# A change to a kernel

A Trainium2 kernel in raw Bass. Each change is traced through the code before it is run; then its result is given, and at the end why.

## The inputs

From the reference program:

~~~python
D_MODEL = 2048
BATCH = 1
SEQ = 512
DEPTH = 2
D_MIX = D_MODEL
SSD_WIDTH = D_MIX // 2
SSD_HEAD_DIM = 64
SSD_HEADS = SSD_WIDTH // SSD_HEAD_DIM
SSD_GROUPS = 2
SSD_STATE = 128
SSD_CONV = 4
SSD_CHUNK = 128
SSD_CONV_DIM = SSD_WIDTH + 2 * SSD_GROUPS * SSD_STATE
CFM_WIDTH = D_MIX // 4
CFM_KERNEL = 31
ATT_WIDTH = D_MIX // 4
ATT_HEAD_DIM = 64
ATT_V_DIM = 2 * ATT_HEAD_DIM
ATT_HEADS = ATT_WIDTH // ATT_V_DIM
Q_BLOCK = 128
ROPE_THETA = 10000.0
EPS = 1e-6
SPLIT_SIZES = (
    SSD_WIDTH,
    SSD_CONV_DIM,
    SSD_HEADS,
    CFM_WIDTH,
    CFM_WIDTH,
    CFM_WIDTH,
    ATT_HEADS * 2 * ATT_HEAD_DIM,
    ATT_HEADS * 2 * ATT_HEAD_DIM,
    ATT_HEADS * ATT_V_DIM,
    ATT_WIDTH,
)
D_IN = 6160
DEPTH_2 = 1
PLE_DIM = 256
ATT_HEADS_2 = 16
ATT_HD = 64
ATT_W = ATT_HEADS_2 * ATT_HD
ROT_DIM = ATT_HD // 4
ROPE_THETA_2 = 500000.0
DILATION_CFG = ((128, 1), (512, 4), (2048, 16))
HG_HEADS = 8
HG_DK = 128
HG_DV = 128
HG_W = HG_HEADS * HG_DV
HG_CHUNK = 64
def setup_inputs(seed=0):
    out = dict(first_inputs(seed))
    for name, value in second_inputs(seed + 1).items():
        if name != "x":
            out[name + "_2"] = value
    return out
def setup_inputs(seed=0):
    import zlib
    import numpy as np
    out = dict(_drawn_inputs(seed))
    spreads = {}
    factors = {'norm_w': 3.254,
     'ssd_conv_b': 3.446,
     'ssd_norm_w': 5.198,
     'cfm_conv_b': 8.0,
     'cfm_ln_w': 8.0,
     'cfm_ln_b': 8.0,
     'att_q_norm_w': 8.0,
     'att_k_norm_w': 8.0,
     'att_lambda_q1': 2.686,
     'att_lambda_k1': 4.326,
     'att_lambda_q2': 5.711,
     'att_lambda_k2': 8.0,
     'att_subln_w': 8.0,
     'lb_fwd_2': 64.0,
     'lb_bwd_2': 64.0,
     'ssd_d': 8.0,
     'g_pre_2': 5.572,
     'g_post_2': 8.0,
     'g_hg_2': 8.0,
     'g_ple_2': 7.817}
    for name, (base, spread) in spreads.items():
        noise = np.random.default_rng([zlib.crc32(name.encode()), seed]).standard_normal(out[name].shape)
        drawn = base * np.exp(spread * noise) if base else spread * noise
        out[name] = __import__('jax').numpy.asarray(drawn.astype(out[name].dtype))
    for name, factor in factors.items():
        out[name] = (out[name] * factor).astype(out[name].dtype)
    return out
~~~

## The kernel

This version passes the check below. Parts that the changes do not touch are left out, as marked.

~~~python
import math
from contextlib import ExitStack
import numpy as np
import concourse.bass as bass
from concourse import mybir
F32 = mybir.dt.float32
F32R = mybir.dt.float32r
I32 = mybir.dt.int32
ALU = mybir.AluOpType
ACT = mybir.ActivationFunctionType
AX = mybir.AxisListType
P = 128
T = 512
D = 2048
KT = D // P
NC = T // P
DEPTH = 2
EPS = 1e-6
SSD_W, SSD_H, SSD_HD = 1024, 16, 64
# ... lines 20 to 28 left out
def _columns(spec):
    at, out = 0, {}
    for name, n in spec:
        out[name] = at
        at += n
    return out, at
PAR1, NPAR1 = _columns([
# ... lines 36 to 42 stand in the diff
NLEV = 6 * 4 * 32
LEVELS = (16, 8, 4, 2, 1, 0)
TWO_PI = 2.0 * math.pi
LOG_FLOOR = -64.0 * math.log(2.0)
PI_PARTS = (6.28125, 0.00193023681640625, 5.066394805908203e-06)
PI_PARTS = PI_PARTS + (TWO_PI - sum(PI_PARTS),)
class Signal:
    def __init__(self, sem, when, step):
        self.sem, self.step, self.value, self.when = sem, step, 0, when
    def inc(self, *event):
        self.value += self.step
        if event:
            self.when[event] = self.value
        return self.sem, self.step
    def mark(self, *event):
        self.when[event] = self.value
    def at(self, *event):
        return self.sem, self.when.get(event, 1)
    def now(self):
        return self.sem, self.value
# ... lines 63 to 65 left out
class Signals:
    def __init__(self, ctx, nc, when):
        def signal(name, step=1):
            return Signal(ctx.enter_context(nc.semaphore(f"s_{name}")), when.setdefault(name, {}), step)
        self.unit, self.pe, self.act, self.dve = signal("unit"), signal("pe"), signal("act"), signal("dve")
        self.hi, self.lo = signal("hi"), signal("lo")
        self.piece = [[signal(f"piece{b}{n}", 16) for n in range(PIECES)] for b in range(2)]
# ... lines 73 to 81 stand in the diff
    if h == 3:
        return [("az", l, 1), ("az", l, 2), ("az", l, 3)]
    return [("k", l, h + 1), ("v", l, h + 1), ("q", l, h + 2) if h < 2 else ("az", l, 0)]
def band_after(i):
    return ([(n, 2, i + 1) for n in ("bq", "bk", "bv", "bg")] if i < 7
# ... lines 87 to 89 left out
def _numbered():
    names = []
    for l in range(DEPTH):
# ... lines 93 to 100 left out
            names += att_after(l, h)
        names += [("wo", l, j) for j in range(KT)]
    for i in range(8):
        names += [(n, 2, i) for n in ("bq", "bk", "bv", "bg")]
# ... lines 105 to 111 stand in the diff
FIRST = {l: [("bc", l, v) for v in range(4)] for l in range(DEPTH)}
FIRST[2] = [(n, 2, 0) for n in ("bq", "bk", "bv", "bg")]
UNSCALED = [name for names in FIRST.values() for name in names]
BY_DVE = frozenset(u for name, u in UNIT.items() if (name[0] == "wo" and name[1] < DEPTH) or name in UNSCALED)
def _banks():
    bank, last, held = {}, {}, {}
    for name, u in UNIT.items():
# ... lines 119 to 124 left out
        elif name in UNSCALED and FIRST[l].index(name) >= 2:
            b = {2: 4, 3: 2}[FIRST[l].index(name)]
        bank[u], last[u], held[b] = b, held.get(b), u
# ... lines 128 to 138 left out
PIECES = 4
PIECE = KT * P // PIECES
CS16 = [slice(k * P, (k + 1) * P) for k in range(KT)]
M31 = CFM_K - 1
CS = [slice(c * P, (c + 1) * P) for c in range(NC)]
# ... lines 144 to 146 left out
def par2(m, name, j=0, n=1):
    return m.par2[:, PAR2[name] + j:PAR2[name] + j + n]
def gain(m, stage):
    return par1(m, "norm_w", 0, KT) if stage < DEPTH else par2(m, "g_pre", 0, KT)
def cols(t, table, name, n):
    return t[:, table[name]:table[name] + n]
def chunks(ap):
    return ap.rearrange("p (c n) -> p c n", n=P)
def flat(ap):
    return ap.rearrange("p a n -> p (a n)")
# ... lines 157 to 160 left out
        self.nc, self.at = nc, (nc.sbuf_base + 31) // 32 * 32
        big = self.tile
        self.xT = big("xT", [P, KT, T])
        self.y = self.xT
        self.h_hi, self.h_lo = big("h_hi", [P, KT, T], F32R), big("h_lo", [P, KT, T], F32R)
        self.w_raw = [big(f"w_raw{b}", [P, KT * P]) for b in range(2)]
        self.w_hi = [big(f"w_hi{b}", [P, KT * P], F32R) for b in range(2)]
        self.w_lo = [big(f"w_lo{b}", [P, KT * P], F32R) for b in range(2)]
        self.con = big("con", [P, NCON])
        self.ident, self.ones, self.tri = (cols(self.con, CON, n, P) for n in ("ident", "ones", "tri"))
        self.pick = cols(self.con, CON, "pick", SSD_H)
        self.sumsq, self.newton = big("sumsq", [P, T]), big("newton", [P, T])
        self.raw_m = [big(f"raw{n}", [P, MARGIN + T]) for n in range(5)]
        self.raw = [r[:, MARGIN:] for r in self.raw_m]
        self.par1, self.par2 = big("par1", [P, NPAR1]), big("par2", [P, NPAR2])
        self.rs_ssd = big("rs_ssd", [P, T])
        self.lqk, self.lam = big("lqk", [P, 2]), big("lam", [P, 4])
        self.lb, self.one_lb, self.less_lb = (big(n, [P, 2, 8]) for n in ("lb", "one_lb", "less_lb"))
        self.bank = [ctx.enter_context(nc.psum_tensor(f"bank{b}", [P, T], F32)) for b in range(8)]
        self.base = self.at
        self.at = SBUF_END - 4 * NCON1
# ... lines 182 to 186 left out
        self.rec, self.last = Recurrent(self), Last(self)
# ... lines 188 to 195 left out
        self.at = self.base
# ... lines 197 to 199 left out
        self.sq = [m.bank[b] for b in (4, 5, 6, 7)]
# ... lines 201 to 204 left out
        self.rs, self.tmp, self.root = m.rs_ssd, m.raw[4], m.bank[6]
# ... lines 206 to 217 left out
        m.at = m.norm.end
# ... lines 219 to 222 left out
        self.parts = m.raw[3]
# ... lines 224 to 230 left out
        self.mu, self.rs, self.tmp = t("mu"), t("rs"), t("tmp")
# ... lines 232 to 240 left out
        m.at = m.cfm.uc_end
        self.wT = [t(f"wT{b}", [P, NC, P]) for b in range(2)]
        m.at = m.cfm.end
# ... lines 244 to 252 left out
        self.sq = [m.bank[2 + b] for b in range(2)]
# ... lines 254 to 260 left out
        m.at = m.norm.end
# ... lines 262 to 269 left out
class Recurrent:
    def __init__(self, m):
# ... lines 272 to 277 left out
        m.at = m.band.low_end
        self.gx = t("gx", [P, 2, T])
        assert m.at <= m.norm.end
        m.at = m.norm.end
# ... lines 282 to 287 left out
        self.diag = weights[:, :].rearrange("p (c n) -> p c n", n=T + P)
        assert m.at >= m.band.end
        self.cum, self.gz = t("cum", [P, 2, NC, P + 1]), t("gz")
class Last:
# ... lines 292 to 315 stand in the diff
    t, bank = nc.tensor, m.bank
    pe, act, dve = s.pe, s.act, s.dve
    def leave(*name):
        pe.mark("fence", *name)
    def begin(u):
        if LAST[u] is not None:
            t.wait_ge(*(dve if LAST[u] in BY_DVE else act).at("evac", LAST[u]))
    def tiles(u, lo, hi):
        b = u % 2
        for k in range(lo, hi):
            if k % (KT // PIECES) == 0:
                t.wait_ge(*s.lo.at(u, k // (KT // PIECES)))
# ... lines 328 to 333 left out
    def unit(name, part=0, parts=1):
        u, size = UNIT[name], KT // parts
        if part == 0:
            begin(u)
        tiles(u, part * size, part * size + size)
# ... lines 339 to 341 left out
    def behind(names, stage, lo, hi, free=None):
        us = [UNIT[name] for name in names]
        if lo == 0:
            for u in us:
                begin(u)
        for k in range(lo, hi):
            if stage is not None:
                t.wait_ge(*dve.at("h_lo", stage, k))
            for u in us:
                mm = tiles(u, k, k + 1)
            if k < KT - 1 and (free is not None or k % 4 == 3):
                mm.then_inc(*pe.inc("free", free, k))
            if k < KT - 1 and k % 4 == 3:
                pe.mark("piece", us[0], k // 4)
    def mean_square(*name):
        t.matmul(bank[2][:, :], m.ones, m.sumsq[:, :], start=True, stop=True).then_inc(*pe.inc("ms", *name))
    def first_pair():
        behind(FIRST[0][0:2], ("raw", 0), 0, KT)
    def norm(stage):
        behind(FIRST[stage][0:2], ("raw", stage), 0, 4)
        t.wait_ge(*dve.at("sumsq", stage - 1, KT - 1))
        mean_square("norm", stage)
        behind(FIRST[stage][0:2], ("raw", stage), 4, KT)
    def ssd(l):
        q = m.ssd
        t.wait_ge(*s.wd.at(l))
        for k in range(0, KT, 4):
            if l == 0 and k == 8:
                t.wait_ge(*s.con.at("con"))
                t.wait_ge(*dve.at("sumsq", "x", KT - 1))
# ... lines 372 to 377 left out
        t.wait_ge(*dve.at("ms", "norm", l))
        behind(FIRST[l][2:4], None, 0, 2, l)
        t.wait_ge(*act.at("dt_parts", l))
        t.matmul(bank[3][0:SSD_H, :], m.pick, q.parts[:, :], start=True, stop=True).then_inc(*pe.inc("dt", l))
        behind(FIRST[l][2:4], None, 2, 4, l)
        t.wait_ge(*dve.at("lqk", l))
        t.matmul(bank[5][:, 0:2], m.ones[0:64, :], m.lqk[0:64, :], start=True, stop=True).then_inc(*pe.inc("lam", l))
# ... lines 385 to 511 left out
    def attention(l):
# ... lines 513 to 524 left out
        def turn(h, qb):
            n = 4 * h + qb
            ps = (bank[3], bank[7])[qb % 2]
# ... lines 528 to 677 left out
    def recurrent():
# ... lines 679 to 722 left out
        def finish(j):
            t.wait_ge(*act.at("osq", 3, j))
            t.matmul(bank[7][:, :], m.ones, q.th[0][:, :], start=True, stop=True).then_inc(*pe.inc("ms", "rec", j))
        def freeing(name, part):
# ... lines 727 to 730 left out
            mm.then_inc(*pe.inc("read", 2, part))
# ... lines 732 to 756 left out
        gate, pair = ("hg", 2, 7), (("wo", 2, 0), ("wo", 2, 1))
        def keep_running(n):
            spare = bank[BANK[UNIT["hg", 2, 6]]]
            t.wait_ge(*act.at("evac", UNIT["hg", 2, 6]))
# ... lines 761 to 779 left out
        behind(pair, ("out", 2), 0, 4)
        combine(7)
        behind(pair, ("out", 2), 4, 6)
        finish(7)
        behind(pair, ("out", 2), 6, KT)
# ... lines 785 to 849 stand in the diff
            norm(l)
        ssd(l)
        conformer(l)
        attention(l)
# ... lines 854 to 858 left out
def scalar_engine(nc, io, m, s):
    a, bank = nc.scalar, m.bank
# ... lines 861 to 865 left out
    def evac(name, dst):
# ... lines 867 to 869 left out
        a.activation(dst, bank[BANK[u]][:, :], ACT.Copy).then_inc(*act.inc("evac", u))
    def rstd(dst, tmp, *name):
        a.wait_ge(*dve.at("ms", *name))
        a.wait_ge(*act.now())
        a.activation(dst, tmp, ACT.Abs_reciprocal_sqrt).then_inc(*act.inc("rs", *name))
    def silu_parts(src, half, th, *name):
        a.wait_ge(*act.now())
        a.activation(half, src, ACT.Copy, scale=0.5).then_inc(*act.inc())
        a.wait_ge(*act.now())
        a.activation(th, src, ACT.Tanh, scale=0.5).then_inc(*act.inc("silu", *name))
    def keep_x(stage, j):
        if j % 4 == 3:
            at = slice(j - 3, j + 1)
            a.dma_start(io["xs"][at, :, :].rearrange("a p n -> p a n"), m.xT[:, at, :]).then_inc(*s.xs.inc("x", stage))
    def fetch_x(stage):
        for n in range(4):
            at = slice(4 * n, 4 * n + 4)
            a.wait_ge(*dve.at("h_lo", ("out", stage), 4 * n + 3))
            kept = io["x"] if stage == 0 else io["xs"]
            a.dma_start(m.xT[:, at, :], kept[at, :, :].rearrange("a p n -> p a n")).then_inc(*s.xr[n].inc(stage))
    def round_y(stage, lo, hi):
        a.wait_ge(*act.now())
        a.activation(flat(m.h_hi[:, lo:hi, :]), flat(m.y[:, lo:hi, :]), ACT.Copy).then_inc(*act.inc("h_hi", stage, lo))
    def raw_hi(stage, j, src):
        a.wait_ge(*act.now())
        a.activation(m.h_hi[:, j, :], src, ACT.Copy, scale=gain(m, stage)[:, j:j + 1]).then_inc(*act.inc("h_hi", ("raw", stage), j))
    def first_pair():
        q = m.first
        a.dma_start(m.par1[:, :], io["par1"][0, :, :]).then_inc(*s.par.inc(0))
        a.wait_ge(*dve.at("zeroed"))
        a.activation(m.newton[:, 0:1], m.sumsq[:, 0:1], ACT.Square).then_inc(*act.inc())
        a.wait_ge(*s.par.at(0))
        def square(n):
            if n >= 4:
                a.wait_ge(*dve.at("sumsq", "x", n - 4))
            a.wait_ge(*act.now())
            a.activation(q.sq[n % 4][:, :], m.xT[:, n, :], ACT.Square).then_inc(*act.inc("squared", n))
        for n in range(KT):
# ... lines 908 to 910 left out
            if n == 2:
                a.dma_start(m.con[:, :], io["con"]).then_inc(*s.con.inc("con"))
            if n == 6:
                a.dma_start(m.ssd.wd[:, :, :], io["wdt"][0, :, :, :]).then_inc(*s.wd.inc(0))
# ... lines 915 to 918 left out
        a.dma_start(m.con1[:, :], io["con1"]).then_inc(*s.con1.inc("con1"))
# ... lines 920 to 942 left out
        a.activation(z, z, ACT.Exp, scale=-1.0).then_inc(*act.inc("dt_z", l))
# ... lines 944 to 1044 left out
    def conformer(l):
        q = m.cfm
        fence("cfm", l)
        def gate(c):
            a.wait_ge(*act.at("evac", UNIT["g", l, c]))
            if c:
                a.wait_ge(*dve.at("up", l, c - 1))
            a.wait_ge(*act.now())
            a.activation(q.th[:, :], m.raw[1], ACT.Tanh, scale=0.5).then_inc(*act.inc())
            a.wait_ge(*act.now())
            a.activation(q.tmp[:, :], m.raw[0], ACT.Copy, scale=0.5).then_inc(*act.inc("gate", l, c))
# ... lines 1056 to 1073 left out
        sq = (q.th, q.tmp)
# ... lines 1075 to 1087 left out
        for p in range(2):
# ... lines 1089 to 1094 left out
            a.activation(flat(q.th4[:, 2 * p:2 * p + 2, :]), flat(q.uc[:, 2 * p:2 * p + 2, :]), ACT.Tanh,
                         scale=0.5).then_inc(*act.inc("uth", l, p))
# ... lines 1097 to 1114 left out
        for at in (0, 64):
            for dst, src in ((at, at + 32), (at + 32, at)):
                a.dma_start(q.tq[n][dst:dst + 32, :], q.uq[n][src:src + 32, :]).then_inc(*s.half[n].inc("att", l, h))
    def attention(l):
# ... lines 1119 to 1124 left out
        def gate(h):
            if h >= 2:
                a.wait_ge(*dve.at("gated", l, h - 2))
            a.wait_ge(*act.now())
            a.activation(q.tq[h % 2][:, :], m.raw[(3, 0, 1, 2)[h]], ACT.Tanh, scale=0.5).then_inc(*act.inc("silu", "az", l, h))
        def scores(h, qb):
# ... lines 1131 to 1133 left out
            for c in range(2):
                a.wait_ge(*act.now())
                a.activation(q.sc[b][c][:, 0:w], q.sc[b][c][:, 0:w], ACT.Exp, scale=0.125, bias=sm[:, 2 + c:3 + c],
                             accum_out=sm[:, 4 + c:5 + c]).then_inc(*act.inc("exp", l, n))
# ... lines 1138 to 1251 left out
    def banded():
# ... lines 1253 to 1287 left out
        def scores(n):
            sm, sc = q.sm[n % 2], q.sc[n % 2]
            a.wait_ge(*dve.at("max", 2, n))
            for hh in range(2):
                a.wait_ge(*act.now())
                a.activation(sc[hh][:, :], sc[hh][:, :], ACT.Exp, scale=0.125, bias=sm[:, 2 + hh:3 + hh],
                             accum_out=sm[:, 4 + hh:5 + hh]).then_inc(*act.inc("exp", 2, n))
# ... lines 1295 to 1325 left out
    def recurrent():
# ... lines 1327 to 1382 left out
        def output(j):
            a.wait_ge(*pe.at("o", 3, j))
            a.wait_ge(*act.now())
            a.activation(m.y[:, 8 + j, :], bank[2][:, :], ACT.Copy).then_inc(*act.inc("oT", 3, j))
# ... lines 1387 to 1389 left out
            a.activation(q.th[0][:, :], m.y[:, 8 + j, :], ACT.Square).then_inc(*act.inc("osq", 3, j))
        def rstd_ln(j):
            a.wait_ge(*dve.at("ms", "rec", j))
            a.wait_ge(*act.now())
            a.activation(q.th[0][:, :], q.th[1][:, :], ACT.Ln).then_inc(*act.inc())
        def rstd_exp(j):
            a.wait_ge(*act.now())
            a.activation(q.th[0][:, :], q.th[0][:, :], ACT.Exp, scale=-0.5).then_inc(*act.inc("rs", "rec", j))
# ... lines 1398 to 1449 left out
        a.wait_ge(*dve.at("gated", 3, 6))
        round_y(stage, 12, KT - 1)
        rstd(q.th[0][:, :], q.th[1][:, :], "rec", 7)
        a.wait_ge(*dve.at("gated", 3, 7))
        round_y(stage, KT - 1, KT)
        fetch_x(2)
# ... lines 1456 to 1472 stand in the diff
            a.activation(m.h_hi[:, j, :], m.xT[:, j, :], ACT.Copy).then_inc(*act.inc("h_hi", "post", j))
        def turned_x(j):
# ... lines 1475 to 1493 stand in the diff
            if j >= 2:
                a.wait_ge(*dve.at("sumsq", 2, j - 2))
            a.wait_ge(*act.now())
            a.activation(q.sq[j % 2][:, :], bank[BANK[u]][:, :], ACT.Square).then_inc(*act.inc("zsq", j))
            a.wait_ge(*act.now())
            a.activation(q.z[:, j, :], bank[BANK[u]][:, :], ACT.Copy, scale=par2(m, "g_post", j)).then_inc(*act.inc("evac", u))
# ... lines 1500 to 1549 stand in the diff
        conformer(l)
        attention(l)
        out_product(l)
    banded()
    recurrent()
    last()
def vector_engine(nc, m, s):
    v, bank = nc.vector, m.bank
# ... lines 1558 to 1562 left out
    def rstd_sum(tmp, src, scale, *name):
        v.wait_ge(*dve.now())
        v.tensor_scalar(tmp, src, scale, EPS, ALU.mult, ALU.add).then_inc(*dve.inc("ms", *name))
    def rstd(dst, tmp, *name):
        v.wait_ge(*act.at("rs", *name))
        v.wait_ge(*dve.now())
        v.tensor_tensor(m.newton[:, :], dst, dst, ALU.mult).then_inc(*dve.inc())
        v.wait_ge(*dve.now())
        v.scalar_tensor_tensor(m.newton[:, :], m.newton[:, :], -0.5, tmp, ALU.mult, ALU.mult).then_inc(*dve.inc())
        v.wait_ge(*dve.now())
        v.scalar_tensor_tensor(dst, m.newton[:, :], 1.5, dst, ALU.add, ALU.mult).then_inc(*dve.inc("rstd", *name))
        v.wait_ge(*dve.now())
    def add_square(sq, *name):
        v.wait_ge(*dve.now())
        v.tensor_tensor(m.sumsq[:, :], m.sumsq[:, :], sq, ALU.add).then_inc(*dve.inc(*name))
    def zero_sumsq():
        v.wait_ge(*dve.now())
        v.memset(m.sumsq[:, :], 0.0).then_inc(*dve.inc())
# ... lines 1581 to 1584 left out
    def low(stage, j, src):
        v.wait_ge(*act.at("h_hi", stage, j))
        v.wait_ge(*dve.now())
        v.tensor_tensor(m.h_lo[:, j, :], src, m.h_hi[:, j, :].bitcast(F32), ALU.subtract).then_inc(
            *dve.inc("h_lo", stage, j))
    def low_flat(stage, lo, hi, y=m.y, rounded=None):
        v.wait_ge(*act.at("h_hi", stage, lo if rounded is None else rounded))
        v.wait_ge(*dve.now())
        v.tensor_tensor(flat(m.h_lo[:, lo:hi, :]), flat(y[:, lo:hi, :]), flat(m.h_hi[:, lo:hi, :]).bitcast(F32), ALU.subtract).then_inc(
# ... lines 1594 to 1596 left out
    def first_pair():
        q = m.first
        v.memset(m.sumsq[:, :], 0.0).then_inc(*dve.inc("zeroed"))
# ... lines 1600 to 1612 left out
    def raw_low(stage, j):
        v.wait_ge(*act.at("h_hi", ("raw", stage), j))
        v.wait_ge(*dve.now())
        v.scalar_tensor_tensor(m.h_lo[:, j, :], m.xT[:, j, :], gain(m, stage)[:, j:j + 1], m.h_hi[:, j, :].bitcast(F32), ALU.mult,
                               ALU.subtract).then_inc(*dve.inc("h_lo", ("raw", stage), j))
    def root(stage):
# ... lines 1619 to 1642 left out
            v.tensor_tensor(m.raw[n], bank[BANK[u]][:, :], m.norm.rs[:, :], ALU.mult).then_inc(*dve.inc("evac", u))
# ... lines 1644 to 1807 left out
        for n, at in enumerate(order):
# ... lines 1809 to 1823 left out
    def conformer(l):
# ... lines 1825 to 1860 left out
        sq = (q.th, q.tmp)
# ... lines 1862 to 1907 left out
    def attention(l):
# ... lines 1909 to 1941 left out
        def gate(h):
            y, b = m.y[:, 12 + h, :], h % 2
            v.wait_ge(*act.at("silu", "az", l, h))
            v.wait_ge(*dve.now())
            v.scalar_tensor_tensor(q.uq[b][:, :], q.tq[b][:, :], 1.0, m.raw[(3, 0, 1, 2)[h]], ALU.add, ALU.mult).then_inc(
                *dve.inc())
            v.wait_ge(*dve.now())
            v.scalar_tensor_tensor(y, y, 0.5, q.uq[b][:, :], ALU.mult, ALU.mult).then_inc(*dve.inc("gated", l, h))
# ... lines 1950 to 1997 left out
            v.tensor_tensor(m.xT[:, j, :], bank[BANK[u]][:, :], m.xT[:, j, :], ALU.add).then_inc(*dve.inc("evac", u))
# ... lines 1999 to 2033 left out
        inc, exc = slice(1, P + 1), slice(0, P)
# ... lines 2035 to 2081 left out
        for part in PI_PARTS:
# ... lines 2083 to 2139 left out
    def recurrent():
# ... lines 2141 to 2174 left out
        def blocks(j):
# ... lines 2176 to 2184 left out
            v.tensor_reduce(q.near[:, :], q.small[:, :, :].rearrange("p l x -> p x l"), AX.X, ALU.add).then_inc(*dve.inc("near", j))
        def mean(j):
            v.wait_ge(*pe.at("ms", "rec", j))
            rstd_sum(q.th[1][:, :], bank[7][:, :], 0.25 / P, "rec", j)
        def finish(j):
# ... lines 2190 to 2192 left out
            v.scalar_tensor_tensor(y, y, par2(m, "g_hg"), q.th[0][:, :], ALU.mult, ALU.mult).then_inc(*dve.inc("o", 3, j))
        def open_gate(j):
            rec_twice_silu(q.gz[:, :], m.raw[4], m.sumsq[:, :], "hg", j)
        def gate(j):
            y = m.y[:, 8 + j, :]
            v.wait_ge(*dve.now())
            v.scalar_tensor_tensor(y, y, 0.25, q.gz[:, :], ALU.mult, ALU.mult).then_inc(*dve.inc("gated", 3, j))
# ... lines 2200 to 2246 left out
        gate(7)
        low(stage, KT - 1, m.y[:, KT - 1, :])
    def last():
        q = m.last
        fence("last")
        zero_sumsq()
# ... lines 2253 to 2296 stand in the diff
        conformer(l)
        attention(l)
        out_product(l)
    banded()
    recurrent()
    last()
def pool_engine(nc, m, s):
    g = nc.gpsimd
    def split(u, n):
        b, part = u % 2, slice(n * PIECE, (n + 1) * PIECE)
        g.tensor_scalar(m.w_hi[b][:, part], m.w_raw[b][:, part], 1.0, 1.0, ALU.mult, ALU.mult).then_inc(*s.hi.inc(u, n))
        g.wait_ge(*s.hi.at(u, n))
        g.tensor_tensor(m.w_lo[b][:, part], m.w_raw[b][:, part], m.w_hi[b][:, part].bitcast(F32), ALU.subtract).then_inc(
# ... lines 2310 to 2315 left out
    while u < N_UNITS:
# ... lines 2317 to 2320 left out
        for n in range(PIECES):
            if behind_pair and n < PIECES - 1:
                g.wait_ge(*s.pe.at("piece", u - 2, n))
            elif u - 1 in OUT_PAIR and n < PIECES - 1:
                g.wait_ge(*s.pe.at("read", OUT_PAIR[u - 1], n))
            elif n == 0 or behind_pair or u - 1 in OUT_PAIR:
                g.wait_ge(*s.unit.at(us[-1] - 2))
# ... lines 2328 to 2333 stand in the diff
        nc.sync.dma_start(m.xT[:, lo:hi, :], io["x"][lo:hi, :, :].rearrange("a p n -> p a n")).then_inc(*s.x[b].inc("x"))
    def pieces(n):
        for u in range(2):
            at = slice(n * PIECE, (n + 1) * PIECE)
            nc.sync.dma_start(m.w_raw[u][:, at], io["wall"][u, :, at]).then_inc(*s.piece[u][n].inc("w"))
# ... lines 2339 to 2346 left out
    pieces(3)
    for u in range(2, N_UNITS):
        b = u % 2
        nc.sync.wait_ge(*s.lo.at(u - 2, PIECES - 1))
# ... lines 2351 to 2357 stand in the diff
    with ExitStack() as ctx:
        m, s = Memory(ctx, nc), Signals(ctx, nc, when)
        sync_engine(nc, io, m, s)
        pool_engine(nc, m, s)
        tensor_engine(nc, m, s)
        scalar_engine(nc, io, m, s)
        vector_engine(nc, m, s)
def _constants():
# ... lines 2366 to 2386 left out
    for h in LEVELS:
        m = (s == t) if h == 0 else ((s // (2 * h) == t // (2 * h)) & (s // h != t // h))
        lev.append(np.tile(m.astype(f), (1, 4)))
# ... lines 2390 to 2396 left out
def _units(w):
    k, n = w.shape
    return w.reshape(KT, P, n // P, P).transpose(2, 1, 0, 3).reshape(n // P, P, KT * P)
def _layout(a):
    f = np.float32
    parts = []
    for l in range(DEPTH):
# ... lines 2404 to 2414 left out
        for h in range(4):
            parts += [four[n][j:j + 1] for n, _, j in att_after(l, h)]
        parts.append(_units(a["w_out"][l]))
    w = a["w_in_2"][0]
    nine = [_units(w[:, 1024 * n:1024 * (n + 1)]) for n in range(9)]
    for j in range(8):
        parts += [s[j:j + 1] for s in nine[:4]]
    of = {"hq": nine[4], "hf": nine[5], "hb": nine[6], "hv": nine[7], "hg": nine[8]}
# ... lines 2423 to 2429 stand in the diff
        wdt[l, :, :, 0:SSD_H] = a["w_in"][l][:, COL_DT:COL_DT + SSD_H].reshape(KT, P, SSD_H).transpose(1, 0, 2)
    cols = lambda v: v.reshape(-1, P).T
    par1 = np.zeros((DEPTH, P, NPAR1), f)
    for l in range(DEPTH):
        def put(name, v):
            par1[l, :v.shape[0], PAR1[name]:PAR1[name] + v.shape[1]] = v
        put("norm_w", cols(a["norm_w"][l]))
# ... lines 2437 to 2444 left out
        put("qn", np.tile(a["att_q_norm_w"][l], 2)[:, None])
        put("kn", np.tile(a["att_k_norm_w"][l], 2)[:, None])
        put("subln", a["att_subln_w"][l][:, None])
        put("dt_bias", a["ssd_dt_bias"][l][:, None])
        put("a_log", a["ssd_a_log"][l][:, None])
        put("lq", np.stack([a["att_lambda_q1"][l], a["att_lambda_q2"][l]], 1))
        put("lk", np.stack([a["att_lambda_k1"][l], a["att_lambda_k2"][l]], 1))
# ... lines 2452 to 2462 stand in the diff
    a = {n: np.asarray(v) for n, v in inputs.items()}
    a["lbf"], a["lbb"] = a["lb_fwd_2"], a["lb_bwd_2"]
    arrays = {n: np.ascontiguousarray(v) for n, v in _layout(a).items()}
    def program(when):
        nc = bacc.Bacc("TRN2", target_bir_lowering=False, num_devices=1, dynamic_dma_scratch_size=1024)
        io = {n: nc.dram_tensor(f"in_{n}", v.shape, mybir.dt.from_np(v.dtype), kind="ExternalInput").ap()
              for n, v in arrays.items()}
        io["out"] = nc.dram_tensor("out", (T, D), F32, kind="ExternalOutput").ap()
        io["xs"] = nc.dram_tensor("x_scratch", (KT, P, T), F32).ap()
        io["acs"] = nc.dram_tensor("acs_scratch", (SSD_H, T), F32).ap()
# ... lines 2473 to 2479 left out
~~~

## The check

Each version is built for the chip and then run in the instruction-level simulator with its race detector on. The run must end, and the outputs must be finite and agree with the reference within bounds. A version can fail by a data race, a semaphore race, a deadlock, NaN or inf, wrong values, a read of memory that it has not written, or a refusal by the build. The simulator fills memory that was never written with NaN and refuses most reads of bytes that still belong to an earlier tile. The race detector takes semaphore waits and drains, with what follows from them, as order. Queue order serves between TensorE's matmuls and transposes, except in the row-tile case below; on another engine it does not order a compute instruction's write after an earlier compute instruction's read, whatever the distance. It also counts as data races, when nothing orders them, two engines on one PSUM bank and 32-partition quadrant, reads included; two matmuls from different row tiles of one tiling mode into one bank and quadrant; and two Pool instructions in which different Q7 cores both read or both write the same 16 partitions, the cores being counted from each operand's start partition. A wait on an engine's compute instruction covers its earlier compute instructions. Most reads of SBUF or PSUM bytes last written under another tensor's name are refused, padding included.

## Change 1, to the kernel above

~~~diff
--- before.py
+++ after.py
@@ -36,7 +36,7 @@
     ("norm_w", KT), ("conv_w", N_CONV * SSD_K), ("conv_b", N_CONV), ("d", 8), ("ssd_norm_w", 8),
     ("cfm_w", 4 * CFM_K), ("cfm_b", 4), ("ln_w", 4), ("ln_b", 4), ("qn", 1), ("kn", 1), ("subln", 1),
     ("dt_bias", 1), ("a_log", 1), ("lq", 2), ("lk", 2), ("lam_init", 1), ("one_minus", 1)])
-PAR2, NPAR2 = _columns([("g_pre", KT), ("g_post", KT), ("g_ple", KT), ("g_hg", 1), ("lbf", 16), ("lbb", 16)])
+PAR2, NPAR2 = _columns([("g_pre", KT), ("g_post", KT), ("g_hg", 1), ("lbf", 16), ("lbb", 16)])
 CON, NCON = _columns([("ident", P), ("ones", P), ("tri", P), ("pick", SSD_H)])
 CON1, NCON1 = _columns([("blk", P), ("cos", T), ("sin", T), ("causal", T)])
 CON2, NCON2 = _columns([("band", 896), ("inv", 1)])
@@ -73,9 +73,10 @@
         self.half = [signal(f"half{n}", 16) for n in "qk"]
         self.raw = [signal(f"raw{b}", 16) for b in range(2)]
         self.con, self.con1, self.par, self.wd, self.pos, self.p = (signal(n, 16) for n in ("con", "con1", "par", "wd", "pos", "p"))
+        self.gple, self.pool = signal("gple", 16), signal("pool")
         self.par2 = signal("par2", 16)
         self.acs, self.abc, self.xs = (signal(n, 16) for n in ("acs", "abc", "xs"))
-        self.wpp, self.out = ([signal(f"{n}{b}", 16) for b in range(2)] for n in ("wpp", "out"))
+        self.out = [signal(f"out{b}", 16) for b in range(2)]
         self.x = [signal(f"x{b}", 16) for b in range(len(X_PARTS))]
         self.xr = [signal(f"xr{b}", 16) for b in range(4)]
 def att_after(l, h):
@@ -105,7 +106,7 @@
     names += [(n, 2, 0) for n in ("hf", "hb", "hq", "hv")]
     for j in range(8):
         names += rec_after(j)
-    names += [("wo", 2, j) for j in range(KT)] + [("pg", 2, j) for j in range(KT)]
+    names += [("wo", 2, j) for j in range(KT)] + [("e", 2, n) for n in range(2)] + [("pg", 2, j) for j in range(KT)]
     return {name: u for u, name in enumerate(names)}
 UNIT = _numbered()
 N_UNITS = len(UNIT)
@@ -292,24 +293,26 @@
     def __init__(self, m):
         t = m.stage("last")
         self.z = t("z", [P, KT, T])
-        self.yo = t("yo", [P, 4, T])
+        self.phi, self.plo = (t(n, [P, 2, T], F32R) for n in ("phi", "plo"))
+        top = m.at
+        m.at -= 16 * T
+        self.gple = t("gple", [P, 4, T])
+        assert m.at == top
         self.early = t("early", [P, 8, T])
-        self.pin = self.early[:, 0:4, 0:2 * P]
-        self.rs, self.tmp = t("rs"), m.raw[4]
-        self.sums, self.root, self.step = (t(n, [P, 2 * NC]) for n in ("sums", "root", "step"))
+        self.rs, self.tmp, self.post = t("rs"), m.raw[4], m.bank[2]
+        self.sums, self.root, self.step = t("sums", [P, NC, NC]), t("root", [P, NC]), t("step", [P, 2 * NC])
+        self.part, self.power = t("part", [P, NC]), t("power", [P, 1])
         self.sq = [m.bank[4 + b] for b in range(2)]
-        self.pT = m.raw[0:2]
-        self.w = [self.yo[:, 2 * b:2 * b + 2, :] for b in range(2)]
-        self.gate = [self.yo[:, b, :] for b in range(2)]
-        self.gained = [self.yo[:, 2 + b, :] for b in range(2)]
-        self.e = [self.early[:, j, :] for j in range(8)] + [self.z[:, 3, :], m.raw[2], m.raw[3], self.z[:, 7, :]]
-        self.e += [m.rs_ssd[:, :], m.newton[:, :], m.raw[4], self.rs[:, :]]
-    def turned(self, j):
-        return self.z[:, j // 4:KT:4, j % 4 * P:j % 4 * P + P]
+        self.junk = m.bank[3]
+        self.p = m.raw[0:2]
+        self.e = [self.early[:, j, :] for j in range(8)] + m.raw[0:4] + [m.rs_ssd[:, :], self.rs[:, :], m.raw[4], m.newton[:, :]]
 EARLY_BANK = (3, 6, 7)
-FREED_BY = {8: 3, 11: 7, 13: 0, 14: 0, 15: KT - 1}
-def product_bank(j):
-    return EARLY_BANK[j % 3] if j < 8 else 2 + j % 2
+GATE_BANK = (0, 1, 4, 5)
+SCRATCH_E = 13
+def gate_done(s, n, c):
+    return s.unit.at(UNIT["pg", 2, 4 * n + 3]) if c == NC - 1 else s.pe.at("pg", n, c)
+def product_done(s, j):
+    return s.unit.at(UNIT["e", 2, j // 8]) if j % 8 == 7 else s.pe.at("e", j)
 def ssd_after(l, i):
     return [(n, l, j) for j in (i + 1, i + 5) for n in ("x", "z")] if i < 3 else [("a", l, 0), ("g", l, 0)]
 def tensor_engine(nc, m, s):
@@ -785,65 +788,59 @@
     def last():
         q = m.last
         leave("last")
-        for j in range(2, 8):
-            unit(("wo", 2, j))
-        t.wait_ge(*s.p.at("p"))
-        for k in range(2):
-            for c in range(NC):
-                mm = t.transpose(bank[2 + k][:, CS[c]], q.pin[:, c, CS[k]], m.ident)
-            mm.then_inc(*pe.inc("pt", k))
-        for j in range(8, KT):
+        for j in range(2, KT):
             unit(("wo", 2, j))
         def product(j):
-            bk = product_bank(j)
-            if j % 4 == 0:
-                t.wait_ge(*s.wpp[j // 4 % 2].at(j // 4))
+            u, n, c, ps = UNIT["e", 2, j // 8], j // 4, j % 4, bank[EARLY_BANK[j % 3]]
             if j == 0:
-                t.wait_ge(*act.at("pT", 1))
+                t.wait_ge(*dve.at("p_lo"))
             elif j < 3:
                 t.wait_ge(*act.at("evac", UNIT["wo", 2, 13 + j]))
-            elif j == 8:
-                t.wait_ge(*dve.at("ms", "post"))
             else:
-                t.wait_ge(*act.at("e", j - 2 if j > 9 else j - 3))
+                t.wait_ge(*act.at("e", j - 3))
+            if c == 0:
+                t.wait_ge(*s.lo.at(u, 2 * (n % 2) + 1))
             for k in range(2):
-                mm = t.matmul(bank[bk][:, :], q.w[j // 4 % 2][:, k, CS[j % 4]], q.pT[k], start=(k == 0), stop=(k == 1))
-            mm.then_inc(*pe.inc("wpp", j))
+                at = slice((2 * (n % 2) + k) * T, (2 * (n % 2) + k) * T + T)
+                for h, w in ((q.phi, m.w_lo[u % 2]), (q.plo, m.w_hi[u % 2]), (q.phi, m.w_hi[u % 2])):
+                    mm = t.matmul(ps[:, :], h[:, k, CS[c]], w[:, at], start=(k == 0 and w is m.w_lo[u % 2]),
+                                  stop=(k == 1 and h is q.phi and w is m.w_hi[u % 2]))
+            mm.then_inc(*(s.unit.inc(u) if j % 8 == 7 else pe.inc("e", j)))
+        def gate_part(n, v, r, c):
+            u, k = UNIT["pg", 2, 4 * n + v], 4 * v + r
+            at = slice(r * T, r * T + T)
+            for h, w in ((m.h_hi, m.w_lo[u % 2]), (m.h_lo, m.w_hi[u % 2]), (m.h_hi, m.w_hi[u % 2])):
+                mm = t.matmul(bank[GATE_BANK[c]][:, :], h[:, k, CS[c]], w[:, at], start=(k == 0 and w is m.w_lo[u % 2]),
+                              stop=(k == KT - 1 and h is m.h_hi and w is m.w_hi[u % 2]))
+            if c == NC - 1 and r == 3:
+                mm.then_inc(*s.unit.inc(u))
+            elif k == KT - 1:
+                mm.then_inc(*pe.inc("pg", n, c))
         def turn_back(k):
-            t.wait_ge(*(act.at("turned", "x", k - 2) if k >= 2 else act.at("e", 7 - 2 * k)))
+            t.wait_ge(*(act.at("turned", "x", k - 2) if k >= 2 else act.at("e", 13 + k)))
             for c in range(NC):
                 mm = t.transpose(bank[6 + k % 2][:, CS[c]], m.xT[:, k, CS[c]], m.ident)
             mm.then_inc(*pe.inc("turned", "x", k))
-        def turn_gated(j):
-            t.wait_ge(*act.at("gained", j))
-            if j < 2:
-                t.wait_ge(*act.at("turned", "x", KT - 2 + j))
-            else:
-                t.wait_ge(*act.at("turned", "z", j - 2))
-            for c in range(NC):
-                mm = t.transpose(bank[6 + j % 2][:, CS[c]], q.gained[j % 2][:, CS[c]], m.ident)
-            mm.then_inc(*pe.inc("turned", "z", j))
         product(0)
         product(1)
         t.wait_ge(*dve.at("sumsq", 2, KT - 1))
         mean_square("post")
-        for j in range(2, 8):
+        for j in range(2, KT):
             product(j)
         for k in range(KT):
-            behind((("pg", 2, 0), ("pg", 2, 1)), "post", k, k + 1)
+            t.wait_ge(*s.lo.at(UNIT["pg", 2, k // 4], k % 4))
+            t.wait_ge(*dve.at("h_lo", "post", k))
+            for c in range(NC):
+                gate_part(0, k // 4, k % 4, c)
             turn_back(k)
-            if k % 2:
-                product(8 + k // 2)
-        for j in range(2, KT):
-            unit(("pg", 2, j), 0, 2)
-            turn_gated(j - 2)
-            unit(("pg", 2, j), 1, 2)
-        turn_gated(KT - 2)
-        t.wait_ge(*dve.at("sumsq", 3, KT - 1))
-        for c in range(NC):
-            mm = t.matmul(bank[2][:, 2 * c:2 * c + 2], m.sumsq[:, CS[c]], m.ones[:, 0:2], start=True, stop=True)
-        mm.then_inc(*pe.inc("ms", "ple"))
-        turn_gated(KT - 1)
+        for n in range(1, NC):
+            for v in range(NC):
+                t.wait_ge(*s.lo.at(UNIT["pg", 2, 4 * n + v], PIECES - 1))
+                for c in range(NC):
+                    if v == 0:
+                        t.wait_ge(*dve.at("product", n - 1, c))
+                    for r in range(4):
+                        gate_part(n, v, r, c)
     first_pair()
     for l in range(DEPTH):
         if l:
@@ -1456,17 +1453,16 @@
     def last():
         q = m.last
         fence("last")
-        a.dma_start(q.pin, io["p"].rearrange("(c p) d -> p c d", p=P)).then_inc(*s.p.inc("p"))
-        def load_wpp(n):
-            a.dma_start(q.w[n % 2], io["wpp"][:, :, n * T:(n + 1) * T]).then_inc(*s.wpp[n % 2].inc(n))
+        for k in range(2):
+            a.dma_start(q.p[k], io["p"][k, :, :]).then_inc(*s.p.inc("p"))
         def root_table():
             a.activation(q.step[:, :], m.ones[:, 0:2 * NC], ACT.Abs_reciprocal_sqrt).then_inc(*act.inc())
         def keep_product(j):
-            a.wait_ge(*pe.at("wpp", j))
-            if j in FREED_BY:
-                a.wait_ge(*dve.at("x", FREED_BY[j]))
-            a.wait_ge(*act.now())
-            a.activation(q.e[j], bank[product_bank(j)][:, :], ACT.Copy).then_inc(*act.inc("e", j))
+            a.wait_ge(*product_done(s, j))
+            if j >= SCRATCH_E:
+                a.wait_ge(*dve.at("x", 0))
+            a.wait_ge(*act.now())
+            a.activation(q.e[j], bank[EARLY_BANK[j % 3]][:, :], ACT.Copy).then_inc(*act.inc("e", j))
         def post_hi(j):
             a.wait_ge(*dve.at("x", j))
             a.wait_ge(*act.now())
@@ -1475,19 +1471,24 @@
             a.wait_ge(*pe.at("turned", "x", j))
             a.wait_ge(*act.now())
             a.activation(m.xT[:, j, :], bank[6 + j % 2][:, :], ACT.Copy).then_inc(*act.inc("turned", "x", j))
-        def turned_z(j):
-            a.wait_ge(*pe.at("turned", "z", j))
-            a.wait_ge(*act.now())
-            a.activation(q.turned(j), chunks(bank[6 + j % 2][:, :]), ACT.Copy).then_inc(*act.inc("turned", "z", j))
-        load_wpp(0)
-        load_wpp(1)
+        def gate(n, c):
+            a.wait_ge(*gate_done(s, n, c))
+            a.wait_ge(*act.now())
+            a.activation(bank[GATE_BANK[c]][:, :], bank[GATE_BANK[c]][:, :], ACT.Sigmoid).then_inc(*act.inc("pg", n, c))
+            a.wait_ge(*dve.at("product", n, c))
+            a.wait_ge(*act.now())
+            a.activation(q.junk[:, :], q.e[4 * n + c], ACT.Square, accum_out=q.sums[:, c, n:n + 1]).then_inc(*act.inc("psq", n, c))
+        def rooted(c):
+            a.wait_ge(*s.pool.at("root", c))
+            a.wait_ge(*act.now())
+            a.activation(q.z[:, 4 * c + 3, :], q.z[:, 4 * c + 3, :], ACT.Copy, scale=q.root[:, c:c + 1]).then_inc(*act.inc("rooted", c))
         for j in range(KT):
             u = UNIT["wo", 2, j]
             if j == 8:
+                a.wait_ge(*s.p.at("p"))
                 for k in range(2):
-                    a.wait_ge(*pe.at("pt", k))
                     a.wait_ge(*act.now())
-                    a.activation(q.pT[k], bank[2 + k][:, :], ACT.Copy).then_inc(*act.inc("pT", k))
+                    a.activation(q.phi[:, k, :], q.p[k], ACT.Copy).then_inc(*act.inc("p_hi"))
             if j == KT - 1:
                 root_table()
             a.wait_ge(*s.unit.at(u))
@@ -1500,50 +1501,42 @@
         keep_product(0)
         keep_product(1)
         rstd(q.rs[:, :], q.tmp, "post")
-        keep_product(2)
-        keep_product(3)
-        load_wpp(2)
+        for j in range(2, 8):
+            keep_product(j)
         post_hi(0)
-        keep_product(4)
+        keep_product(8)
         post_hi(1)
-        keep_product(5)
-        keep_product(6)
+        keep_product(9)
+        keep_product(10)
         post_hi(2)
-        keep_product(7)
-        load_wpp(3)
-        for j in range(3, KT):
-            post_hi(j)
-            turned_x(j - 3)
-            if j % 2 == 0:
-                keep_product(6 + j // 2)
-        turned_x(KT - 3)
-        turned_x(KT - 2)
-        keep_product(KT - 2)
-        turned_x(KT - 1)
-        keep_product(KT - 1)
-        for j in range(KT):
-            b, u = j % 2, UNIT["pg", 2, j]
-            if j >= 3:
-                turned_z(j - 3)
-            if j >= 2:
-                a.wait_ge(*dve.at("gated", j - 2))
-            a.wait_ge(*s.unit.at(u))
-            a.wait_ge(*act.now())
-            a.activation(q.gate[b], bank[u % 2][:, :], ACT.Sigmoid).then_inc(*act.inc("evac", u))
-            a.wait_ge(*dve.at("gated", j))
-            if j >= 2:
-                a.wait_ge(*dve.at("sumsq", 3, j - 2))
-            a.wait_ge(*act.now())
-            a.activation(q.sq[b][:, :], q.e[j], ACT.Square).then_inc(*act.inc("psq", j))
-            if j >= 2:
-                a.wait_ge(*pe.at("turned", "z", j - 2))
-            a.wait_ge(*act.now())
-            a.activation(q.gained[b], q.e[j], ACT.Copy, scale=par2(m, "g_ple", j)).then_inc(*act.inc("gained", j))
-        turned_z(KT - 3)
-        root_table()
-        rstd(q.root[:, :], q.sums[:, :], "ple")
-        turned_z(KT - 2)
-        turned_z(KT - 1)
+        keep_product(11)
+        keep_product(12)
+        post_hi(3)
+        keep_product(13)
+        keep_product(14)
+        post_hi(4)
+        keep_product(15)
+        a.dma_start(flat(q.gple[:, :, :]), io["gple"].partition_broadcast(P)).then_inc(*s.gple.inc("gple"))
+        post_hi(5)
+        post_hi(6)
+        for k in range(7, KT):
+            turned_x(k - 7)
+            post_hi(k)
+        a.wait_ge(*act.now())
+        a.activation(q.step[:, :], m.ones[:, 0:2 * NC], ACT.Sigmoid).then_inc(*act.inc())
+        for k in range(KT - 7, KT):
+            turned_x(k)
+        for n in range(NC - 1):
+            for c in range(NC):
+                gate(n, c)
+        gate(NC - 1, 0)
+        gate(NC - 1, 1)
+        rooted(0)
+        gate(NC - 1, 2)
+        rooted(1)
+        gate(NC - 1, 3)
+        rooted(2)
+        rooted(3)
     first_pair()
     for l in range(DEPTH):
         ssd(l)
@@ -2253,44 +2246,61 @@
         for j in range(KT):
             v.wait_ge(*act.at("zsq", j))
             add_square(q.sq[j % 2][:, :], "sumsq", 2, j)
+            if j == 8:
+                v.wait_ge(*act.at("p_hi"))
+                for k in range(2):
+                    v.wait_ge(*dve.now())
+                    v.tensor_tensor(q.plo[:, k, :], q.p[k], q.phi[:, k, :].bitcast(F32), ALU.subtract).then_inc(*dve.inc("p_lo"))
         v.wait_ge(*pe.at("ms", "post"))
         rstd_sum(q.tmp, bank[2][:, :], 1.0 / D, "post")
-        rstd(q.rs[:, :], q.tmp, "post")
+        v.wait_ge(*act.at("rs", "post"))
+        v.wait_ge(*dve.now())
+        v.tensor_tensor(m.newton[:, :], q.rs[:, :], q.rs[:, :], ALU.mult).then_inc(*dve.inc())
+        v.wait_ge(*dve.now())
+        v.scalar_tensor_tensor(m.newton[:, :], m.newton[:, :], -0.5, q.tmp, ALU.mult, ALU.mult).then_inc(*dve.inc())
+        v.wait_ge(*dve.now())
+        v.scalar_tensor_tensor(q.post[:, :], m.newton[:, :], 1.5, q.rs[:, :], ALU.add, ALU.mult).then_inc(*dve.inc())
         for j in range(KT + 1):
             if j < KT:
                 v.wait_ge(*act.at("evac", UNIT["wo", 2, j]))
                 v.wait_ge(*dve.now())
-                v.tensor_tensor(q.z[:, j, :], q.z[:, j, :], q.rs[:, :], ALU.mult).then_inc(*dve.inc())
+                v.tensor_tensor(q.z[:, j, :], q.z[:, j, :], q.post[:, :], ALU.mult).then_inc(*dve.inc())
                 if j % 4 == 0:
                     v.wait_ge(*s.xr[j // 4].at(2))
                 v.wait_ge(*dve.now())
                 v.tensor_tensor(m.xT[:, j, :], m.xT[:, j, :], q.z[:, j, :], ALU.add).then_inc(*dve.inc("x", j))
             if j:
                 low("post", j - 1, m.xT[:, j - 1, :])
-        v.wait_ge(*pe.at("ms", "post"))
-        zero_sumsq()
-        for j in range(KT):
-            v.wait_ge(*act.at("evac", UNIT["pg", 2, j]))
-            v.wait_ge(*act.at("e", j))
-            v.wait_ge(*dve.now())
-            v.tensor_tensor(q.e[j], q.gate[j % 2], q.e[j], ALU.mult).then_inc(*dve.inc("gated", j))
-            v.wait_ge(*act.at("psq", j))
-            add_square(q.sq[j % 2][:, :], "sumsq", 3, j)
-        v.wait_ge(*pe.at("ms", "ple"))
-        rstd_sum(q.sums[:, :], bank[2][:, 0:2 * NC], 1.0 / D, "ple")
-        v.wait_ge(*act.at("rs", "ple"))
-        v.wait_ge(*dve.now())
-        v.tensor_tensor(q.step[:, :], q.root[:, :], q.root[:, :], ALU.mult).then_inc(*dve.inc())
-        v.wait_ge(*dve.now())
-        v.scalar_tensor_tensor(q.step[:, :], q.step[:, :], -0.5, q.sums[:, :], ALU.mult, ALU.mult).then_inc(*dve.inc())
-        v.wait_ge(*dve.now())
-        v.scalar_tensor_tensor(q.root[:, :], q.step[:, :], 1.5, q.root[:, :], ALU.add, ALU.mult).then_inc(*dve.inc())
-        v.wait_ge(*act.at("turned", "z", KT - 1))
-        for c in range(NC):
-            row, x = flat(q.z[:, 4 * c:4 * c + 4, :]), m.xT[:, :, CS[c]]
-            v.wait_ge(*dve.now())
-            v.scalar_tensor_tensor(chunks(row), chunks(row), q.root[:, 2 * c:2 * c + 1], x, ALU.mult, ALU.add).then_inc(
-                *dve.inc("final", c))
+        def gated(n, c):
+            v.wait_ge(*act.at("pg", n, c))
+            v.wait_ge(*act.at("e", 4 * n + c))
+            v.wait_ge(*dve.now())
+            v.tensor_tensor(q.e[4 * n + c], bank[GATE_BANK[c]][:, :], q.e[4 * n + c], ALU.mult).then_inc(*dve.inc("product", n, c))
+        def gained(n, c):
+            v.wait_ge(*s.gple.at("gple"))
+            v.wait_ge(*dve.now())
+            v.tensor_tensor(q.z[:, 4 * c + n, :], q.e[4 * n + c], q.gple[:, n, :], ALU.mult).then_inc(*dve.inc())
+        def final(c):
+            row, x = flat(q.z[:, 4 * c:4 * c + 3, :]), m.xT[:, 0:12, CS[c]]
+            v.wait_ge(*s.pool.at("root", c))
+            v.wait_ge(*act.at("turned", "x", KT - 1))
+            v.wait_ge(*dve.now())
+            v.scalar_tensor_tensor(chunks(row), chunks(row), q.root[:, c:c + 1], x, ALU.mult, ALU.add).then_inc(*dve.inc("final", c))
+        for n in range(NC - 1):
+            for c in range(NC):
+                gated(n, c)
+                gained(n, c)
+        v.wait_ge(*act.at("psq", NC - 2, NC - 1))
+        v.wait_ge(*dve.now())
+        v.tensor_reduce(q.part[:, :], q.sums[:, :, 0:3], AX.X, ALU.add).then_inc(*dve.inc("part"))
+        gated(NC - 1, 0)
+        gated(NC - 1, 1)
+        final(0)
+        gated(NC - 1, 2)
+        final(1)
+        gated(NC - 1, 3)
+        final(2)
+        final(3)
     first_pair()
     for l in range(DEPTH):
         ssd(l)
@@ -2328,6 +2338,27 @@
             for b in us:
                 split(b, n)
         u += len(us)
+    q, n = m.last, NC - 1
+    def add(c):
+        g.wait_ge(*s.act.at("rooted", c))
+        g.wait_ge(*s.act.at("turned", "x", KT - 1))
+        row = chunks(q.z[:, 4 * c + n, :])
+        g.tensor_tensor(row, row, m.xT[:, 12:16, CS[c]], ALU.add).then_inc(*s.pool.inc("final", c))
+    g.memset(q.power[:, :], -0.5).then_inc(*s.pool.inc())
+    g.wait_ge(*s.pool.now())
+    g.wait_ge(*s.gple.at("gple"))
+    for c in range(NC):
+        g.wait_ge(*s.dve.at("product", n, c))
+        g.tensor_tensor(q.z[:, 4 * c + n, :], q.e[4 * n + c], q.gple[:, n, :], ALU.mult).then_inc(*s.pool.inc("gained", c))
+        g.wait_ge(*s.act.at("psq", n, c))
+        g.tensor_scalar(q.root[:, c:c + 1], q.sums[:, c, n:n + 1], q.part[:, c:c + 1], 1.0 / D, ALU.add, ALU.mult).then_inc(*s.pool.inc())
+        g.wait_ge(*s.pool.now())
+        g.tensor_scalar(q.root[:, c:c + 1], q.root[:, c:c + 1], EPS, None, ALU.add).then_inc(*s.pool.inc())
+        g.wait_ge(*s.pool.now())
+        g.tensor_tensor(q.root[:, c:c + 1], q.root[:, c:c + 1], q.power[:, :], ALU.pow).then_inc(*s.pool.inc("root", c))
+        if c:
+            add(c - 1)
+    add(n)
 def sync_engine(nc, io, m, s):
     def x_part(b):
         lo, hi = X_PARTS[b]
@@ -2351,7 +2382,9 @@
         nc.sync.dma_start(m.w_raw[b][:, :], io["wall"][u, :, :]).then_inc(*s.raw[b].inc(u))
     for c in range(NC):
         nc.sync.wait_ge(*s.dve.at("final", c))
-        nc.sync.dma_start(io["out"][CS[c], :], flat(m.last.z[:, 4 * c:4 * c + 4, :])).then_inc(*s.out[c % 2].inc(c))
+        nc.sync.dma_start(io["out"][CS[c], 0:3 * T], flat(m.last.z[:, 4 * c:4 * c + 3, :])).then_inc(*s.out[0].inc(c))
+        nc.sync.wait_ge(*s.pool.at("final", c))
+        nc.sync.dma_start(io["out"][CS[c], 3 * T:], m.last.z[:, 4 * c + 3, :]).then_inc(*s.out[1].inc(c))
     for b in range(2):
         nc.sync.wait_ge(*s.out[b].now())
 def build(nc, io, when):
@@ -2423,7 +2456,9 @@
     parts += [of[n][0:1] for n in ("hf", "hb", "hq", "hv")]
     for j in range(8):
         parts += [of[n][k:k + 1] for n, _, k in rec_after(j)]
-    parts += [_units(a["w_out_2"][0]), _units(a["w_pg_2"][0])]
+    parts.append(_units(a["w_out_2"][0]))
+    parts.append(a["w_pp_2"][0].reshape(2, P, 2, 2, T).transpose(2, 1, 3, 0, 4).reshape(2, P, KT * P))
+    parts.append(a["w_pg_2"][0].reshape(4, 4, P, 4, T).transpose(3, 0, 2, 1, 4).reshape(KT, P, KT * P))
     wall = np.concatenate(parts, 0)
     wdt = np.zeros((DEPTH, P, KT, 32), f)
     for l in range(DEPTH):
@@ -2452,11 +2487,11 @@
         init = 0.8 - 0.6 * math.exp(-0.3 * l)
         put("lam_init", np.full((P, 1), init, f))
         put("one_minus", np.full((P, 1), 1.0 - init, f))
-    par2 = np.concatenate([cols(a[n][0]) for n in ("g_pre_2", "g_post_2", "g_ple_2", "g_hg_2")] +
+    par2 = np.concatenate([cols(a[n][0]) for n in ("g_pre_2", "g_post_2", "g_hg_2")] +
                           [a[n].reshape(2, 8, P).transpose(2, 0, 1).reshape(P, 16) for n in ("lbf", "lbb")], 1)
     con, con1, con2, con3 = _constants()
     return {"x": a["x"][0].T.reshape(KT, P, T), "wall": wall, "wdt": wdt, "par1": par1, "par2": par2, "con": con, "con1": con1, "con2": con2, "con3": con3,
-            "pos": a["positions_2"], "p": a["p_2"][0, 0], "wpp": a["w_pp_2"][0].reshape(2, P, D).transpose(1, 0, 2)}
+            "pos": a["positions_2"], "p": a["p_2"][0, 0].T.reshape(2, P, T), "gple": a["g_ple_2"][0]}
 def kernel(**inputs):
     import concourse.bacc as bacc
     from concourse.bass_utils import run_bass_kernel_spmd as run
~~~

### Trace

1. Hunks in diff order.
 - PAR2 drops g_ple (81 to 65 columns).
 - Signals add gple and pool; wpp goes; out is rebuilt.
 - Units e0 and e1 enter between wo and pg.
 - Last: phi/plo replace yo, gple overlays them, post = bank 2, junk = bank 3. New tiles are sums [P,4,4], root, part and power. e[8..15] = raw0-3, rs_ssd, rs, raw4, newton.
 - TensorE: products from e units into banks 3/6/7; gate into banks 0/1/4/5; turn_back into 6/7; turn_gated removed.
 - ScalarE: p DMAs, p_hi, reordered keep_product, gple DMA, gate, rooted.
 - VectorE: p_lo, post in bank 2, gated/gained/final.
 - Pool tail: column n = 3, root by pow, add.
 - Sync: output as two DMAs per chunk.
 - Host: new weight layouts, p transposed, gple.

2. Layout of weights. w_pg is reshaped (4,4,P,4,T) and transposed (3,0,2,1,4), giving unit 4n+v with column r*T+t and K row 4v+r. `gate_part` uses `UNIT["pg", 2, 4 * n + v]`, `k = 4 * v + r` and `r * T`, which match. w_pp (2,P,2,2,T) transposed (2,1,3,0,4) gives unit n//2, column (2(n%2)+k)*T, the expression in `product`. Product j = 4n+c is tokens of chunk c by features n*512 onward.

3. Accumulation flags. Product: k=0 with w_lo starts; k=1 with phi and w_hi stops. In the gate, k=0 with w_lo starts once per bank c; the four open groups sit in four separate banks, so no start clears another group's bits (the Trainium skill's PSUM page puts the zero region at one bank). Turn_back writes 6/7 in between, also separate.

4. Overlay. phi and plo take 4096 bytes each and `m.at -= 16 * T` steps back 8192, so gple covers both exactly and the assert holds. Are the matmul reads finished when gple lands? The DMA is issued after keep_product(15), whose `product_done(s, 15)` is the unit increment on the last matmul of product 15. It is then read only as gple, behind s.gple. Closed.

5. xT 32768, h 65536, w 49152, con 1600, sumsq/newton 4096, raws 10240 plus margins, par1 about 960, par2 288, rs_ssd 2048, small ones about 256: about 167 KB with margins near 60 bytes. Last: z 32768, phi/plo 8192, early 16384, rs 2048, small tiles about 192. The sum is near 226600, and with 1024 scratch near 227600 against 229376. MARGIN, SBUF_END and padding are left out. At 32-byte padding, growth is sums +32, part +32, power +32, par2 -64: net 32 bytes. No overflow shows.

6. The p path. Two DMAs raise s.p to 32 and ScalarE waits for that last value before p_hi. raw0/raw1 follow fence("last") and the wait for gated(3,7), which comes after the recurrent stage's printed raw reads. The fence body is left out. VectorE waits p_hi (last value), writes plo, and TensorE waits the second p_lo. keep_product(8) overwrites raw0 only after product 8, which follows p_lo. The removed pin transposes used banks 2/3; bank 3 is first written by product 0, behind p_lo, hence behind both engines' fences.

7. Banks for products. Product 1 waits evac wo14, product 2 evac wo15, product j>=3 waits e(j-3), same bank modulo 3. Turn_back(0) into bank 6 waits e13 (13%3=1, bank 6); turn_back(1) into bank 7 waits e14 (bank 7). Later ones wait turned k-2. Bank 3 becomes junk after e15 was copied out by ScalarE. Banks 4/5 held squares; `dve.at("sumsq", 2, KT - 1)` precedes the gate. Banks 0/1 are covered by evac wo15.

8. Scratch reuse. VectorE writes post to bank 2 from newton and rs after reading the mean square there. Does anything overwrite rs, raw4 or newton early? keep_product(13..15) waits x 0, which follows the post instruction through dve.now. e12 is rs_ssd, not used in this stage. Multiplying z by bank 2 has one PSUM input, which is legal.

9. xT in place. TensorE waits h_lo post k before turn_back(k), so VectorE's low read and ScalarE's post_hi read are finished; turned_x(k) waits the transposes. ScalarE's order post_hi 0..6, then turned 0, post_hi 7, up to turned 8, post_hi 15, then 9..15 meets TensorE's k loop without a circle: TensorE at k=7 needs turned 5, which needs only post_hi up to 12, and those need only VectorE x.

10. Gate cycle. n=0: sigmoid in place on bank c, VectorE multiplies, ScalarE squares e into junk. For n=1, TensorE waits product(0,c) before bank c. c=3 completion uses unit 4n+3; c<3 uses pe on k=15. In both loop orders, c=3 and r=3 is the last matmul reading that weight unit, so the unit increment also frees its buffers.

11. Weight feed. e0 normally waits wo14, e1 wo15, pg0 e0, pg1 e1. Piece waits fit: n%2=0 needs pieces 0 and 1. Could Pool still treat pg0/pg1 as a behind pair? Then `pe.at("piece", u - 2, n)` for pg2 would miss its key and default to 1, overwriting weights under TensorE. The lines defining behind_pair are left out; no printed line shows pg in it.

12. Normalisation. `sums[:, c, n]` comes from accum_out. Part reduces n=0..2 after psq(2,3); Pool reads part after product(3,c), later on VectorE behind dve.now waits. Pool then forms (s3+part)/D behind psq, and +EPS and pow -0.5, each of these two behind pool.now. Pool operands are all SBUF, and all begin at partition 0. No skill line speaks of pow on Pool; nothing printed forbids it.

13. Tail order. Pool writes z[4c+3], then root(c); ScalarE rooted(c) waits root(c), covering the earlier gained. Pool add(c) waits rooted(c). VectorE final(c) touches rows 4c..4c+2 only. Circle check: rooted(0) stands after gate(3,1) and needs psq(3,0), done; final(0) stands before gated(3,2) and needs the same root 0. Pool add(0) stands after root(1), which needs psq(3,1), done before rooted(0). Last trip: root(3) needs psq(3,3), before rooted(2); add(2) then meets rooted(2). No circle.

14. Output. Sync waits dve final(c) for columns 0..1535 and pool final(c) for the rest; each out semaphore is awaited at its full total. Turned xT chunk c gives tokens by features, matching z. par2 and its host order both omit g_ple.

15. Weighing. The riskiest new access is gple over phi/plo, closed by product_done(15). The residual doubts are the unseen pair list in Pool and pow on Pool. The printed lines show no fault, so the forecast is a pass.

Verdict before the run: it passes the check (chance of passing: 77 in 100).

### Result

The version passed the check. It also gave the right result on a Trainium2 chip.

## Why change 1 passed

A near version deadlocked:

~~~text
DeadlockException: Deadlock detected!
simulate(): machine quiescent with 13 timeline(s) still parked — deadlock:
  Core 0: ACT waits for DVE, DVE waits for ACT.
  Core 0: ACT is stuck at I-20155 (EventSemaphore, just before kernel.py:1050): s_dve (Sem103) is 277 and must be >= 278. DVE I-24632 (TensorScalarPtr, kernel.py:1826) would add 1, but comes 1 instruction after I-24631, where DVE is stuck; 1938 more instructions would add to it.
[cut]
~~~

From that version to this one:

~~~diff
--- before.py
+++ after.py
@@ -311,5 +311,5 @@
 SCRATCH_E = 13
 def gate_done(s, n, c):
-    return s.unit.at(UNIT["pg", 2, 4 * n + 3]) if c == NC - 1 else s.pe.at("gate", n, c)
+    return s.unit.at(UNIT["pg", 2, 4 * n + 3]) if c == NC - 1 else s.pe.at("pg", n, c)
 def product_done(s, j):
     return s.unit.at(UNIT["e", 2, j // 8]) if j % 8 == 7 else s.pe.at("e", j)
@@ -816,5 +816,5 @@
                 mm.then_inc(*s.unit.inc(u))
             elif k == KT - 1:
-                mm.then_inc(*pe.inc("gate", n, c))
+                mm.then_inc(*pe.inc("pg", n, c))
         def turn_back(k):
             t.wait_ge(*(act.at("turned", "x", k - 2) if k >= 2 else act.at("e", 13 + k)))
@@ -1475,5 +1475,5 @@
             a.wait_ge(*gate_done(s, n, c))
             a.wait_ge(*act.now())
-            a.activation(bank[GATE_BANK[c]][:, :], bank[GATE_BANK[c]][:, :], ACT.Sigmoid).then_inc(*act.inc("gate", n, c))
+            a.activation(bank[GATE_BANK[c]][:, :], bank[GATE_BANK[c]][:, :], ACT.Sigmoid).then_inc(*act.inc("pg", n, c))
             a.wait_ge(*dve.at("product", n, c))
             a.wait_ge(*act.now())
@@ -2273,5 +2273,5 @@
                 low("post", j - 1, m.xT[:, j - 1, :])
         def gated(n, c):
-            v.wait_ge(*act.at("gate", n, c))
+            v.wait_ge(*act.at("pg", n, c))
             v.wait_ge(*act.at("e", 4 * n + c))
             v.wait_ge(*dve.now())
~~~

The easiest place to break is event naming. `Signal.inc` stores `self.when[event] = self.value`, and `at` looks the value up by name alone, so a name reused on the same signal keeps only the later count. ScalarE's conformer already records `act.inc("gate", l, c)` for l = 0, 1 and c = 0..3. The passing version names the last stage's sigmoid `act.inc("pg", n, c)`, and VectorE waits `act.at("pg", n, c)`. No printed line uses that name on `act` otherwise.

The near version used `"gate", n, c` there, so for n = 0 and 1 eight conformer names took values from the last stage. The printed code calls `scalar_engine` before `vector_engine`, so any VectorE lookup of such a name already finds the later count, even within one build.

The message fits. By recounting the lines, ACT is stuck just before the conformer's Tanh, on `dve.at("up", l, c - 1)`: 277, needing 278. I-24632 would add it, but DVE is stuck at I-24631. That is likely a conformer wait on an `act` "gate" event, whose value ACT reaches only in the last stage. The message names neither event. The deciding rule comes from the code.

The trace in hindsight. No step decided it: none compared new event names with old ones on the same signal. Steps 10 and 13 followed the waits on `act` by place, not by name, so the near version's cycle would have passed unseen.

Step 9 is false: "needs only post_hi up to 12, and those need only VectorE x". `turned_x(5)` is issued at k = 12 before `post_hi(12)`, so it follows post_hi 0..11 and also `turned_x(0)` to `turned_x(4)`, which wait for TensorE's earlier transposes. There is still no cycle.

The result settles step 11's doubt over the unseen `behind_pair` lines and step 12's over `ALU.pow` on Pool, on the chip too. Steps 5, 6 and 11 rested partly on left-out lines.

To carry over. Where semaphore values are looked up by event name, check each new or renamed event against every use of that name on the same signal in all stages, index ranges included.
